# A change to a kernel

A Trainium2 kernel in Tile. Each change is traced through the code before it is run; then its result is given, and at the end why.

## The inputs

From the reference program:

~~~python
D_MODEL = 1024
BATCH = 1
SEQ = 512
DEPTH = 2
N_POOL_LAYERS = DEPTH // 2
N_ATTN_LAYERS = DEPTH - N_POOL_LAYERS
POOL_WINDOWS = (2, 4, 8, 16)
N_POOL_GROUPS = len(POOL_WINDOWS)
POOL_GROUP_DIM = D_MODEL // N_POOL_GROUPS
BRANCHES = ((128, 1), (512, 4), (2048, 16))
N_BRANCHES = len(BRANCHES)
HEAD_DIM = 64
N_HEADS = D_MODEL // HEAD_DIM
D_ATTN = N_HEADS * HEAD_DIM
ATTN_BLOCK = 128
D_FF = 2816
CONV_WIDTH = 3
EPS = 1e-6
ADA_SCALE = 0.5
GRID_W = 64
CTX_LEN = 256
N_HEADS_A = 4
DH_A = 64
DV_A = 2 * DH_A
WIDTH_A = N_HEADS_A * DV_A
N_HEADS_B = 4
DK_B = 64
DV_B = 64
WIDTH_BK = N_HEADS_B * DK_B
WIDTH_B = N_HEADS_B * DV_B
FN_GROUPS = 4
FN_GROUP_DIM = 64
WIDTH_C = FN_GROUPS * FN_GROUP_DIM
MIX_WIDTH = WIDTH_A + WIDTH_B + WIDTH_C
PROJ_SIZES = (WIDTH_A, WIDTH_A, WIDTH_A, WIDTH_BK, WIDTH_BK, WIDTH_BK, WIDTH_B, WIDTH_B, WIDTH_C)
PROJ_WIDTH = 3 * WIDTH_A + 3 * WIDTH_BK + 2 * WIDTH_B + WIDTH_C
CONV_W = 3
Q_BLOCK = 128
CHUNK = 64
ROPE_BASE = 10000.0
def setup_inputs(seed=0):
    out = dict(first_inputs(seed))
    for name, value in second_inputs(seed + 1).items():
        if name != "x":
            out[name + "_2"] = value
    return out
def setup_inputs(seed=0):
    import zlib
    import numpy as np
    out = dict(_drawn_inputs(seed))
    spreads = {}
    factors = {'norm1_g': 3.443,
     'kv_norm_g': 6.249,
     'kv_ada_b': 8.0,
     'ffn_conv_b': 8.0,
     'norm1_w_2': 2.738,
     'lam_qk_2': 3.605,
     'subln_w_2': 4.532,
     'hgrn_norm_w_2': 8.0,
     'conv_b_2': 6.706,
     'norm2_w_2': 4.69}
    for name, (base, spread) in spreads.items():
        noise = np.random.default_rng([zlib.crc32(name.encode()), seed]).standard_normal(out[name].shape)
        drawn = base * np.exp(spread * noise) if base else spread * noise
        out[name] = __import__('jax').numpy.asarray(drawn.astype(out[name].dtype))
    for name, factor in factors.items():
        out[name] = (out[name] * factor).astype(out[name].dtype)
    return out
~~~

## The kernel

This version passes the check below. Parts that the changes do not touch are left out, as marked.

~~~python
import math
from contextlib import ExitStack, nullcontext
from itertools import zip_longest
import numpy as np
import concourse.bass as bass
import concourse.tile as tile
from concourse import mybir
from concourse._compat import with_exitstack
F32 = mybir.dt.float32
F32R = mybir.dt.float32r
U8 = mybir.dt.uint8
AF = mybir.ActivationFunctionType
ALU = mybir.AluOpType
AX = mybir.AxisListType.X
PSUM = bass.MemoryType.PSUM
P = 128
D = 1024
DT = D // P
L = 512
LC = 256
FF = 2816
JT = FF // P
EPS = 1e-6
EXP_LN = "natural_log_exp_and_others"
NX = 2
LEVELS = (64, 32, 16, 8, 4, 2, 1)
def _cols(v):
    v = np.asarray(v)
    return v.reshape(-1, P).T
def _stationary(w):
    k, n = w.shape
    return np.ascontiguousarray(
        w.reshape(k // P, P, n // P, P).transpose(2, 1, 0, 3).reshape(n // P, P, k)
    )
def _moving(w, width):
    k, n = w.shape
    return np.ascontiguousarray(
        w.reshape(k // P, P, n // width, width).transpose(2, 1, 0, 3)
        .reshape(n // width, P, k // P * width)
    )
def _rows(w):
    return np.ascontiguousarray(w.T).reshape(-1, P, w.shape[0])
def _slopes(n):
    def pow2(m):
        start = 2.0 ** (-(2.0 ** -(math.log2(m) - 3)))
        return [start ** (i + 1) for i in range(m)]
    if math.log2(n).is_integer():
        s = pow2(n)
    else:
        c = 2 ** math.floor(math.log2(n))
        s = pow2(c) + pow2(2 * c)[0::2][: n - c]
    return -np.sort(-np.asarray(s, dtype=np.float32))
def _bias_tables():
    sl = _slopes(48).reshape(3, 16)
    neg = np.float32(-1e30)
    pos = np.arange(128)
    t_nat = 4 * (pos % 32) + pos // 32
    da = (t_nat[:, None] + 128) - np.arange(256)[None]
    j = np.arange(128)
    dj = j[:, None] - j[None]
    out = np.empty((16, 128, 2, 256), np.float32)
    for h in range(16):
        out[h, :, 0] = np.where((da >= 0) & (da <= 128), -sl[0, h] * da.astype(np.float32), neg)
        out[h, :, 1, :128] = np.where(dj >= 0, -sl[1, h] * (4 * dj).astype(np.float32), neg)
        ok = (dj >= 0) & (dj % 4 == 0)
        out[h, :, 1, 128:] = np.where(ok, -sl[2, h] * (4 * dj).astype(np.float32), neg)
    return out.reshape(16, 128, 512)
def _rope_tables():
    inv = np.float32(10000.0) ** (-np.arange(0, 32, 2, dtype=np.float32) / np.float32(32))
    t = np.arange(L)
    ar = (t // 64).astype(np.float32)[:, None] * inv
    ac = (t % 64).astype(np.float32)[:, None] * inv
    ang = np.concatenate([ar, ar, ac, ac], axis=-1).T
    ang = np.concatenate([ang, ang], axis=0)
    sign = np.where(np.arange(P) % 32 < 16, -1.0, 1.0).astype(np.float32)[:, None]
    return np.cos(ang).astype(np.float32), (np.sin(ang) * sign).astype(np.float32)
def _dft(n):
    i = np.arange(n)
    ang = 2.0 * np.pi * ((i[:, None] * i[None]) % n) / n
    return np.cos(ang), np.sin(ang)
def _dft_tables():
    cl, s_l = _dft(L)
    lat = np.concatenate([_moving(cl, L), _moving(s_l, L)], axis=0)
    cc, sc = _dft(LC)
    ctx = np.concatenate([_moving(cc, LC), _moving(sc, LC)], axis=2)
    c6, s6 = _dft(64)
    blk = np.zeros((P, 4, P))
    for s, n in ((0, L), (1, LC)):
        f = 1.0 / math.sqrt(n * 64)
        for b in (0, 64):
            blk[b:b + 64, 2 * s, b:b + 64] = c6 * f
            blk[b:b + 64, 2 * s + 1, b:b + 64] = -s6 * f
    return (lat.astype(np.float32), ctx[0].astype(np.float32),
            blk.reshape(P, 4 * P).astype(np.float32))
def _level_masks():
    i = np.arange(P)
    out = [np.eye(P)]
    for h in LEVELS[1:]:
        same = (i[:, None] // (2 * h)) == (i[None] // (2 * h))
        out.append(same & ((i[:, None] // h) != (i[None] // h)))
    return np.ascontiguousarray(np.stack(out, axis=1).astype(np.float32).reshape(P, 7 * P))
class Vecs:
    def __init__(self):
        self.at, self.parts, self.n = {}, [], 0
    def add(self, name, v):
        c = _cols(v)
        self.at[name] = (self.n, c.shape[1])
        self.parts.append(c)
        self.n += c.shape[1]
    def array(self):
        return np.ascontiguousarray(np.concatenate(self.parts, axis=1).astype(np.float32))
def _pack(i):
    i = {k: np.asarray(v) for k, v in i.items()}
    v = Vecs()
    v.add("eps", np.full(P, EPS, np.float32))
    v.add("one", np.ones(P, np.float32))
    v.add("ada_b", i["ada_b"])
    v.add("kv_ada_b", i["kv_ada_b"])
    v.add("b_ada_2", i["b_ada_2"])
    for n in ("norm1_g", "norm2_g", "kv_norm_g", "final_g", "norm1_w_2", "norm2_w_2", "final_norm_w_2",
              "pool_scale", "ffn_conv_w", "ffn_conv_b", "conv_w_2", "conv_b_2", "subln_w_2", "lb_param_2"):
        v.add(n, i[n])
    v.add("hgrn", np.concatenate([i["hgrn_norm_w_2"]] * 2, axis=1))
    a = {"vecs": v.array()}
    a["x"] = np.ascontiguousarray(i["x"][0].T.reshape(DT, P, L))
    a["ctx"] = np.ascontiguousarray(i["ctx_2"][0].T.reshape(DT, P, LC))
    a["c"] = np.ascontiguousarray(np.broadcast_to(i["c"].reshape(1, D), (P, D)))
    a["c2"] = np.stack([i["c_2"].reshape(D), i["c_ctx_2"].reshape(D)])
    a["lam"] = np.ascontiguousarray(np.broadcast_to(i["lam_qk_2"].reshape(1, -1), (P, 512)))
    a["ada0"] = _rows(i["ada_w"][0])
    a["ada1"] = _rows(i["ada_w"][1])
# ... lines 132 to 134 left out
    a["pin"] = _stationary(i["pool_w_in"][0])
    a["pgrp"] = np.concatenate([_stationary(i["pool_w_grp"][0][g]) for g in range(4)], axis=0)
    a["pout"] = _stationary(i["pool_w_out"][0])
    wkv = i["w_kv"].reshape(D, 2, 3, D)
    a["wk"] = _stationary(wkv[:, 0].reshape(D, 3 * D))
    a["wv"] = _stationary(wkv[:, 1].reshape(D, 3 * D))
    a["wq"] = _stationary(i["attn_w_q"][0])
    a["wo"] = _stationary(i["attn_w_o"][0])
    for l in range(2):
        a[f"up{l}"] = _stationary(i["ffn_w_up"][l])
        a[f"down{l}"] = _stationary(i["ffn_w_down"][l])
        w = i["w_in_2"][l]
        st = np.concatenate([w[:, 0:1024], w[:, 1536:2304], w[:, 2560:2816]], axis=1)
        a[f"in{l}"] = _stationary(st)
        a[f"inv{l}"] = _moving(np.concatenate([w[:, 2304:2560], w[:, 2816:3072], w[:, 1024:1536]], axis=1), 256)
        a[f"fnet{l}"] = _stationary(i["w_fnet_2"][l])
        a[f"out{l}"] = _stationary(i["w_out_2"][l])
# ... lines 152 to 155 left out
    a["dftl"], a["dftc"], a["dftb"] = _dft_tables()
    a["lmask"] = _level_masks()
    cnt = np.ones((4, 16), np.float32)
    for g, w in enumerate((2, 4, 8, 16)):
        cnt[g, :w] = np.float32(w) / np.arange(1, w + 1, dtype=np.float32)
    a["cnt"] = np.ascontiguousarray(np.broadcast_to(cnt.reshape(1, 64), (P, 64)))
    bd = np.kron(np.eye(2), np.ones((64, 64)))
# ... lines 163 to 165 left out
class Kern:
    def __init__(self, ctx, tc, aps, at, out):
        self.tc, self.nc, self.a, self.at, self.out = tc, tc.nc, aps, at, out
        nc = self.nc
        pool = lambda name, bufs, **k: ctx.enter_context(tc.tile_pool(name=name, bufs=bufs, reuse_waits="tile", **k))
        self.cst = pool("cst", 1)
        self.wp = pool("wp", 3)
        self.wk = pool("wk", 2)
        self.psum = None
        self.bg, self.bg_rate, self.bg_due = [], 0.0, 0.0
        self.last_silu = self.hold = None
        c = self.cst
        nv = aps["vecs"].shape[1]
        self.vecs = c.tile([P, nv], F32, name="vecs")
        nc.sync.dma_start(self.vecs, aps["vecs"])
        mats = c.tile([P, 2 * P], F32, name="mats")
        nc.sync.dma_start(mats, aps["mats"])
        self.ident = mats[:, 0:P]
        self.bdmask = mats[:, P:2 * P]
        self.ones, self.bones = (c.tile([P, P], F32R, name=n) for n in ("ones", "bones"))
        nc.vector.tensor_scalar(self.ones, self.ident, 0.0, 1.0, op0=ALU.mult, op1=ALU.add)
        nc.vector.tensor_copy(self.bones, self.bdmask)
    def v(self, name, j=None, n=1):
        o, m = self.at[name]
        if j is None:
            return self.vecs[:, o:o + m]
        return self.vecs[:, o + j:o + j + n]
    def behind(self):
        return nullcontext() if self.hold is None else self.tc.issue_after(self.hold.ins)
    def exp_tables(self):
        if self.last_silu is not None:
            with self.tc.issue_after(self.last_silu.ins):
                self.nc.scalar.preload_act_table_set(EXP_LN)
            self.last_silu = None
    def banks(self, **sizes):
        if self.psum:
            self.psum[0].__exit__(None, None, None)
        cm = self.tc.tile_pool(name="ps", bufs=1, reuse_waits="tile", space=PSUM)
        self.psum = cm, cm.__enter__(), sizes
    def bank(self, name="pa", tag="a"):
        _, pool, sizes = self.psum
        n, m = sizes[tag]
        return pool.tile([P, 512 * m], F32, tag=tag, name=name, bufs=n)
    def wprep(self, src, pool=None, eng=None, bufs=2):
        nc = self.nc
        self.run_bg()
        r = self.wp.tile([P, 1024], F32, tag="wr", name="wr", bufs=2)
# ... lines 213 to 217 left out
        if pool is None:
            hi = self.wp.tile([P, 1024], F32R, tag="wh", name="wh")
            lo = self.wp.tile([P, 1024], F32R, tag="wl", name="wl")
        else:
            hi, lo = (pool.tile([P, 1024], F32R, tag=t, name=t, bufs=bufs) for t in ("wxh", "wxl"))
# ... lines 223 to 225 left out
    def mm3(self, ps, whi, wlo, hhi, hlo, first, last):
        mm = self.nc.tensor.matmul
        mm(ps, whi, hhi, start=first, stop=False)
        mm(ps, whi, hlo, start=False, stop=False)
        mm(ps, wlo, hhi, start=False, stop=last)
    def acc(self, ps, W, H, cols, ks=None):
        n = len(H)
        for k in range(n) if ks is None else ks:
            self.mm3(ps, *stationary(W, k), H[k][0][:, cols], H[k][1][:, cols], k == 0, k == n - 1)
    def split(self, src, hi, lo):
        self.nc.scalar.activation(hi, src, AF.Copy)
        self.nc.vector.tensor_tensor(lo, src, hi, op=ALU.subtract)
    def gemv_chunk(self, w, chunk, jobs):
        nc = self.nc
        for t in range(4 * chunk, 4 * chunk + 4):
            r = self.gp.tile([P, D], F32, tag="ada", name="ada", bufs=3)
            nc.sync.dma_start(r, w[t])
            for q, (cond, _, mod) in enumerate(jobs):
                o = r if q == len(jobs) - 1 else self.gp.tile([P, D], F32, tag="adao", name="adao", bufs=1)
# ... lines 245 to 251 left out
    def pace(self, jobs, calls, start=0):
        self.bg = jobs
        self.bg_rate = 4.0 * len(jobs) / calls
        self.bg_due = -start * self.bg_rate
    def run_bg(self, all=False):
        self.bg_due += self.bg_rate
        while self.bg and (all or self.bg_due >= 1.0):
            self.bg_due -= 1.0
            with self.tc.high_priority(-100):
                done = next(self.bg[0], self) is self
            if done:
                self.bg.pop(0)
    def gain(self, name, g, sc):
        t = self.cst.tile([P, sc.shape[-1]], F32, name=name)
        self.nc.vector.scalar_tensor_tensor(t, sc, 1.0, g, op0=ALU.add, op1=ALU.mult)
        return t
    def stat_new(self, n):
        return self.wk.tile([P, 256], F32, tag=f"st{n}", name=f"st{n}", bufs=1)
    def stat_add(self, a, src, first, eng=None, scale=1.0):
        nc = self.nc
        if first:
            nc.scalar.activation(a, src, AF.Square, scale=scale)
        else:
            t = self.wk.tile([P, 256], F32, tag="sq", name="sq")
            nc.scalar.activation(t, src, AF.Square, scale=scale)
            (eng or nc.vector).tensor_tensor(a, a, t, op=ALU.add)
    def sums(self, a, ones, n, ps=None):
        nc = self.nc
        hi = self.wk.tile([P, n], F32R, tag=f"rhi{n}", name="rhi", bufs=1)
        lo = self.wk.tile([P, n], F32R, tag=f"rlo{n}", name="rlo", bufs=1)
        self.split(a, hi, lo)
        if ps is None:
            ps = self.bank("prs", "s")[:, :n]
        nc.tensor.matmul(ps, ones, hi, start=True, stop=False)
        self.last_sum = nc.tensor.matmul(ps, ones, lo, start=False, stop=True)
        return ps
    def rstd(self, a, ones, dim, n, out=None, plus=None, ps=None):
# ... lines 289 to 291 left out
        v = self.wk.tile([P, n], F32, tag=f"rv{n}", name="rv", bufs=1)
        y = self.wk.tile([P, n], F32, tag=f"ry{n}", name="ry", bufs=1)
        r = self.wk.tile([P, n], F32, tag="rstd", name="rstd") if out is None else out
# ... lines 295 to 305 left out
    def modulate(self, src, A, B, rstd, hi, lo):
        nc = self.nc
        n = src.shape[-1]
        t = self.wk.tile([P, 256], F32, tag="mt", name="mt", bufs=3)[:, :n]
        nc.vector.scalar_tensor_tensor(t, src, A, rstd, op0=ALU.mult, op1=ALU.mult)
        nc.scalar.activation(hi, t, AF.Identity, bias=B)
        self.last_lo = nc.vector.scalar_tensor_tensor(lo, t, B, hi, op0=ALU.add, op1=ALU.subtract)
    def resid(self, x, ps, gate):
        self.nc.vector.scalar_tensor_tensor(x, ps, gate, x, op0=ALU.mult, op1=ALU.add)
def hl(pool, name, n, tag=None, bufs=1):
    if not isinstance(tag, tuple):
        tag = ((tag or name) + "h", (tag or name) + "l")
    return tuple(pool.tile([P, n], F32R, tag=t, name=f"{name}{q}", bufs=bufs) for t, q in zip(tag, "hl"))
def both(pool, name, n, tag=None, skip=48):
    t = pool.tile([P, 2 * n + (64 if skip else 0)], F32R, tag=tag or name, name=name, bufs=1)
    return t[:, skip:skip + n], t[:, skip + n:skip + 2 * n]
class Seg:
    def __init__(self, n):
        self.n = n
        self.groups = [(s, 256) for s in range(0, n, 256)]
        self.x = self.H = None
    def new_h(self, pool):
        if self.n == 256:
            pool.tile([P, 48], F32, tag="hpad", name="hpad")
        self.H = [hl(pool, f"h{k}_{self.n}", self.n) for k in range(DT)]
        if self.n == 256:
            pool.tile([P, 16], F32, tag="hpad2", name="hpad2")
def stationary(w, k):
    return w[0][:, k * P:(k + 1) * P], w[1][:, k * P:(k + 1) * P]
def final_part(K, segs, tail, wsrc, Hs, gates, done, more=None):
    stats, sums, started = {}, {}, set()
    early = getattr(done, "sums", None)
    due = min(10, tail * len(Hs[0]) - 1)
    def add(seg, s, m, n):
        xs = seg.x[n][:, s:s + m]
        K.stat_add(stats[seg, s][0], xs, n == 0)
        if more:
            K.stat_add(stats[seg, s][1], xs, n == 0, None, more[1](n))
    for seg in segs:
        for s, m in seg.groups:
            if done:
                stats[seg, s] = [K.stat_new(f"{seg.n}_{s}")]
                if more:
                    stats[seg, s].append(more[0].tile([P, 256], F32, name=f"more{s}"))
# ... lines 350 to 358 left out
    if tail:
        nk = len(Hs[0])
        each = max(8 // nk, 1)
        W = {}
# ... lines 363 to 381 left out
def lead_in(K, segs, outs, wsrcs, Hs, shared=False):
    W = [s if isinstance(s, tuple) else K.wprep(s) for s in wsrcs]
    for si, (seg, H) in enumerate(zip(segs, Hs)):
        for s, m in seg.groups:
            cs = slice(s, s + m)
            jobs = [(k, w, o) for k in range(DT) for w, o in zip(W, outs)]
            if shared and seg.n == 256:
                jobs = [(k, w, o) for w, o in zip(W, outs) for k in range(DT)]
            for k, w, o in jobs:
                K.mm3(o[si][:, cs], *stationary(w, k), H[k][0][:, cs], H[k][1][:, cs], k == 0, k == DT - 1)
def ffn(K, pool, segs, up, down, taps, conv, gates, stages, ring, tail, done, more=None):
    nc = K.nc
    G = {}
    Hs = [seg.H for seg in segs]
    def evac(j, outs):
        G[j] = [hl(pool, f"g{j % ring}_{seg.n}", seg.n) if seg.n == L else both(pool, f"g{j % ring}_{seg.n}", seg.n)
                for seg in segs]
        for seg, (pa, pv), (hi, lo) in zip(segs, outs, G[j]):
            n = seg.n
            ca = pool.tile([P, n], F32, tag=f"ca{n}", name="ca", bufs=2)
# ... lines 402 to 408 left out
            else:
                other = cv = pool.tile([P, n], F32, tag=f"cv{n}", name="cv", bufs=2)
# ... lines 411 to 448 left out
def pool_mixer(K, pool, seg, lead, gates, done):
    nc = K.nc
    a = K.a
    cnt = pool.tile([P, 64], F32, name="cnt", bufs=1)
    nc.sync.dma_start(cnt, a["cnt"])
    H = seg.H
# ... lines 455 to 463 left out
    def project(g):
        ps = K.bank("pi", "b")
        for t in range(2):
            W = K.wprep(a["pin"][2 * g + t])
            K.acc(ps[:, 512 * t:512 * t + 512], W, H, slice(0, L))
        return [ps[:, 512 * t:512 * t + 512] for t in range(2)]
    def pooling(g, pss):
        w = (2, 4, 8, 16)[g]
        pooled = []
        for t in range(2):
            bufs = []
            for q in range(3):
                u = pool.tile([P, 16 + L], F32, tag=f"u{q}", name=f"u{q}", bufs=2)
# ... lines 477 to 493 left out
    def mix(g, pooled):
        for t in range(2):
            n = 2 * g + t
            W = K.wprep(a["pgrp"][n])
            ps = K.bank("pg")
            K.acc(ps, W, pooled, slice(0, L))
            hi, lo = hl(pool, f"mx{n}", L)
            sc = K.v("pool_scale", n)
            nc.scalar.activation(hi, ps, AF.Copy, scale=sc)
            nc.vector.scalar_tensor_tensor(lo, ps, sc, hi, op0=ALU.mult, op1=ALU.subtract)
            mixed[n] = (hi, lo)
# ... lines 505 to 516 left out
def dilated_attention(K, pool, HK, seg, gates, done):
    nc = K.nc
    a = K.a
    H = seg.H
    def by_residue(t):
        return t.rearrange("p (j r) -> p r j", r=4)
    def halves(t):
        return t.rearrange("p (i r j) -> p i r j", i=4, r=4)
    def project(p):
# ... lines 526 to 533 left out
        def to_tokens(b):
            pt = K.bank("pv").rearrange("p (u n) -> p u n", u=4)
            for u in range(4):
                nc.tensor.transpose(pt[:, u], v[b][:, u], K.ident)
            nc.scalar.activation(v[b], pt, AF.Copy)
        for kind, b in jobs:
            if (kind, b) in pre:
                ps = pre[(kind, b)]
            else:
                W = K.wprep(a["w" + kind][b * 8 + p])
# ... lines 544 to 549 left out
            t = pool.tile([P, L], F32, tag=f"{kind}{b}", name=f"{kind}{b}", bufs=2)
# ... lines 551 to 563 left out
    def attend(p, q, k, v):
        nm = pool.tile([P, 2, 2, 4], F32, tag="nm", name="nm", bufs=2)
        den = pool.tile([P, 2, 2, 4], F32, tag="den", name="den", bufs=2)
        biases, probs = [], []
        for hh in range(2):
            biases.append(pool.tile([P, 2, 256], F32, tag="bias", name="bias", bufs=2))
            nc.sync.dma_start(biases[hh].rearrange("p a b -> p (a b)"), a["bias"][2 * p + hh])
            probs.append(pool.tile([P, 8, 256], F32, tag="pr", name="pr", bufs=2))
        for kind in range(2):
            S = [K.bank("ps", "b").rearrange("p (u c) -> p u c", u=4) for _ in range(2)]
# ... lines 574 to 590 left out
        other = pool.tile([P, 2, 2, 4], F32, tag="other", name="other", bufs=2)
# ... lines 592 to 595 left out
        m = pool.tile([P, 2, 4], F32, tag="mj", name="mj", bufs=2)
        e = pool.tile([P, 2, 2, 4], F32, tag="ej", name="ej", bufs=2)
        tot = pool.tile([P, 2, 2, 4], F32, tag="tot", name="tot", bufs=2)
# ... lines 599 to 608 left out
        cb = pool.tile([P, 2, 4], F32, tag="cb", name="cb", bufs=2)
# ... lines 610 to 612 left out
        O = K.bank("po", "s")
        started = [False, False]
        for kind in range(2):
            for u0 in (0, 2):
                ps = K.bank("pt", "b").rearrange("p (u c h n) -> p u c h n", u=2, c=2, h=2)
                pt = pool.tile([P, 2, 2, 2, P], F32, tag="pt", name="pt", bufs=2)
# ... lines 619 to 632 left out
                for u in (u0, u0 + 1):
                    for c in range(int(kind == 0 and u == 0), 2):
                        for hh in range(2):
                            rows = slice(64 * hh, 64 * hh + 64)
                            if kind == 0:
                                vv = v[0][:, u - 1 + c, rows]
                                o = O[rows].rearrange("p (r j) -> p r j", r=4)[:, :, 32 * u:32 * u + 32]
                            else:
                                vv = v[1 + c][:, u, rows]
                                o = O[rows, 128 * u:128 * u + 128]
                            nc.tensor.matmul(o, vv, pt[:, u - u0, c, hh], start=not started[hh],
                                             stop=(kind == 1 and u == 3 and c == 1))
                            started[hh] = True
        if p < 6:
            hi, lo = hl(pool, f"o{p % 2}", L)
# ... lines 648 to 651 left out
    def out_part(first, n, outs, done):
        final_part(K, [seg], 8 if done else 0, lambda t: a["wo"][t][:, first * P:(first + n) * P], [outs], gates, done)
    cur = project(0)
    outs = []
# ... lines 656 to 664 left out
class Mixer:
    def __init__(self, K, seg, li, is_ctx, pool, keep):
        self.K, self.nc, self.seg, self.n, self.li = K, K.nc, seg, seg.n, li
        self.is_ctx, self.pool, self.qpool, self.keep = is_ctx, pool, pool, keep
        self.nb = seg.n // P
        self.only_state = is_ctx and li == 1
        self.q, self.k, self.hg = {}, {}, {}
        nc = K.nc
        self.va = self.cos = None
    def values_pool(self, pool):
        self.kvpool = pool
        if not self.is_ctx:
            nc = self.nc
            self.cos = pool.tile([P, L], F32, name="cos")
            self.sin = pool.tile([P, L], F32, name="sin")
            nc.sync.dma_start(self.cos, self.K.a["cos"])
            nc.sync.dma_start(self.sin, self.K.a["sin"])
        self.va = pool.tile([P, self.nb, 512], F32, name=f"va{self.n}")
        if self.is_ctx:
            self.keep["va"] = self.va
    def out(self, name, pool=None):
        return (pool or self.pool).tile([P, self.n], F32, tag=name, name=name, bufs=1)
    def begin(self, tmp, other=None):
        K, li, nc, seg = self.K, self.li, self.nc, self.seg
        a = K.a
        self.tmp = tmp
        self.cat = {}
        if other:
            self.lmask = other.lmask
            if li == 1:
                self.ln0, self.lb = other.ln0, other.lb
        else:
            self.lmask = self.pool.tile([P, 7, P], U8, name="lmask")
            flat = self.lmask.rearrange("p a b -> p (a b)")
            for c in (slice(0, 448), slice(448, 896)):
                raw = tmp.tile([P, L], F32, tag="gu", name="lmraw", bufs=2)
                nc.sync.dma_start(raw[:, :448], a["lmask"][:, c])
                nc.gpsimd.tensor_copy(flat[:, c], raw[:, :448])
            if li == 1:
                self.bound_logs()
        self.ih = self.pool.tile([P, self.nb, 256], F32, tag="ih", name="ih", bufs=1)
    @staticmethod
    def lead(mixers, order, pool, own):
        K, li = mixers[0].K, mixers[0].li
        ws = [K.wprep(K.a[f"in{li}"][n], *((pool, None, own) if i < own else ())) for i, n in enumerate(order)]
        for m in mixers:
# ... lines 711 to 713 left out
            else:
                outs = [[K.bank("pj")] for _ in range(2)]
                if len(ws) > 2:
                    b = K.bank("pj", "b")
                    outs += [[b[:, 512 * i:512 * i + 512]] for i in range(len(ws) - 2)]
            lead_in(K, [m.seg], outs, ws, [m.seg.H], shared=True)
            for n, o in zip(order, outs):
                m.evac(n, o[0])
    @staticmethod
    def project_all(mixers, order):
        K, li = mixers[0].K, mixers[0].li
        a = K.a
        for n in order:
            if isinstance(n, int):
                W = K.wprep(a[f"in{li}"][n])
# ... lines 729 to 734 left out
            W = [K.wprep(src[:, h * 1024:(h + 1) * 1024]) for h in range(2)]
            for m in mixers:
                m.moving(n, W)
    def project(self, order):
        Mixer.project_all([self], order)
    def moving(self, n, W):
        K, nc, seg = self.K, self.nc, self.seg
        if n == "uf":
            self.uf = [both(self.pool, f"uf{t}", self.n, f"zz{t}", 0) for t in range(2)]
        for blk in range(self.nb):
            s = slice(128 * blk, 128 * blk + 128)
            ps = K.bank("pv")[:, :256]
            for kt in range(DT):
                hh, lo = seg.H[kt]
                w = W[kt // 4]
                ws = slice((kt % 4) * 256, (kt % 4) * 256 + 256)
                nc.tensor.matmul(ps, hh[:, s], w[0][:, ws], start=kt == 0, stop=False)
                nc.tensor.matmul(ps, hh[:, s], w[1][:, ws], start=False, stop=False)
                nc.tensor.matmul(ps, lo[:, s], w[0][:, ws], start=False, stop=kt == DT - 1)
            if n == "uf":
                for t in range(2):
                    K.split(ps[:, 128 * t:128 * t + 128], self.uf[t][0][:, s], self.uf[t][1][:, s])
            elif n == "ih":
                nc.scalar.activation(self.ih[:, blk], ps, AF.Copy)
            else:
                h = int(n[2])
                nc.scalar.activation(self.va[:, blk, 256 * h:256 * h + 256], ps, AF.Copy)
    def evac(self, n, ps):
        K, nc = self.K, self.nc
        if n < 8:
# ... lines 765 to 768 left out
            elif self.is_ctx:
                t = self.k[h] = self.keep["k", h] = self.kvpool.tile([P, self.n], F32, name=f"kc{h}")
# ... lines 771 to 775 left out
            raw = self.tmp.tile([P, L], F32, tag="gu", name="rraw", bufs=2)
            rot = self.tmp.tile([P, L], F32, tag="gs", name="rrot", bufs=2)
# ... lines 778 to 789 left out
        if name == "og":
            u = self.tmp.tile([P, self.n], F32, tag="gu", name="gu", bufs=2)
# ... lines 792 to 797 left out
    def bound_logs(self):
        K, nc = self.K, self.nc
        l0, l1 = K.v("lb_param_2", 0, 4), K.v("lb_param_2", 4, 4)
        m, e0, e1, self.ln0, self.lb = (self.pool.tile([P, 4], F32, name=f"lb{q}") for q in range(5))
        nc.vector.tensor_tensor(m, l0, l1, op=ALU.max)
        nc.vector.tensor_tensor(e0, l0, m, op=ALU.subtract)
        nc.vector.tensor_tensor(e1, l1, m, op=ALU.subtract)
        nc.scalar.activation(e0, e0, AF.Exp)
        nc.scalar.activation(e1, e1, AF.Exp)
        nc.vector.tensor_tensor(e0, e0, e1, op=ALU.add)
        nc.scalar.activation(e0, e0, AF.Ln)
        nc.vector.tensor_tensor(m, m, e0, op=ALU.add)
        nc.vector.tensor_tensor(self.ln0, l0, m, op=ALU.subtract)
        nc.vector.tensor_tensor(self.lb, l1, m, op=ALU.subtract)
        nc.scalar.activation(self.lb, self.lb, AF.Exp)
    def gates_of(self, name, pr, ps):
        K, nc, n = self.K, self.nc, self.n
        z = self.tmp.tile([P, n], F32, tag="gs", name="gz", bufs=2)
        u, a = (self.tmp.tile([P, n], F32, tag="gu", name="gu", bufs=2) for _ in range(2))
        nc.scalar.activation(z, ps, AF.Copy)
        nc.scalar.activation(u, z, AF.Abs)
        nc.scalar.activation(u, u, AF.Exp, scale=-1.0)
# ... lines 820 to 822 left out
        if ("kz", pr) not in self.hg:
            for q in ("kz", "zz"):
                self.hg[q, pr] = self.pool.tile([P, 2 * n], F32, tag=f"{q}{pr}", name=f"{q}{pr}", bufs=1)
        back = name == "zb"
        D, C, X, Y = (self.hg[q, pr][:, o:o + n] for q in ("kz", "zz") for o in (0, n))
        half = lambda t, odd: t.rearrange("p (g two) -> p g two", two=2)[:, :, odd]
        if self.li == 0:
            for odd in range(2):
# ... lines 831 to 840 left out
    def scores(self, pr, pool):
        K, nc, nb, n = self.K, self.nc, self.nb, self.n
        kz, XY = self.hg["kz", pr], self.hg["zz", pr]
        lo, up = slice(0, n), slice(n, 2 * n)
        queries = not self.only_state
        w = 2 * n if queries else n
        own = "c" if self.is_ctx else ""
        out = None
        def products(kt, qt, h):
            S = K.bank("ph", "b").rearrange("p (h u c) -> p h u c", h=2, u=4)[:, :, :nb]
            for c in range(nb):
                cs = slice(c * P, c * P + P)
                for hh in range(2):
                    rows = slice(64 * hh, 64 * hh + 64)
                    nc.tensor.matmul(S[:, hh, c], kt[rows, cs], qt[rows, cs], start=True, stop=True)
            if h == 0:
                nc.scalar.activation(out, S, AF.Copy)
            elif h >= 32:
                for b in range(128 // h):
                    r, c = slice(h * b, h * b + h), slice(h * (b ^ 1), h * (b ^ 1) + h)
                    nc.scalar.activation(out[r, :, :, c], S[r, :, :, c], AF.Copy)
            else:
                mk = self.lmask[:, LEVELS.index(h), None, :].to_broadcast([P, nb, P])
                for hh in range(2):
                    nc.vector.copy_predicated(out[:, hh], mk, S[:, hh])
        def view(t, part, h):
            m = 4 if h < 64 else 2
            part = {4: (slice(0, 4, 3), slice(1, 3)), 2: (slice(0, 1), slice(1, 2))}[m][part]
            return t.rearrange("p (g m h) -> p g m h", m=m, h=h)[:, :, part]
        def each(t, part, h):
            r = view(t, part, 1) if h < 64 else t.rearrange("p (g m h) -> p g m h", m=2, h=1)[:, :, slice(part, part + 1)]
            return r.to_broadcast(list(r.shape[:3]) + [h])
        def decays(XY, h):
            m = 4 if h < 64 else 2
            n1 = n // h
            r = pool.tile([P, n1], F32, tag=f"{own}xy{h}", name="xy", bufs=1 if h < 64 else 2)
            pairs = r.rearrange("p (q g m) -> p q g m", q=2, m=m // 2)
            X, Y = XY[:, 0:n1], XY[:, n1:2 * n1]
            for q, (x, y) in enumerate(((X, Y), (Y, X))):
                nc.vector.tensor_tensor(pairs[:, q], each(x, 0, h)[:, :, :, 0], each(y, 1, h)[:, :, :, 0], op=ALU.mult)
            return r
        new = lambda: pool.tile([P, w], F32, tag=f"{own}cq", name="cq", bufs=2)
        mult = lambda o, x, y: nc.vector.tensor_tensor(o, x, y, op=ALU.mult)
        D, C, X, Y = kz[:, lo], kz[:, up], XY[:, lo], XY[:, up]
        if queries:
            qh = self.hg["qh", pr]
            out = pool.tile([P, 2, nb, P], F32, tag=f"{own}at", name="at", bufs=1)
            t = new()
            ks, Cq = t[:, lo], t[:, up]
            nc.vector.tensor_tensor(ks, C, D, op=ALU.add)
            products(ks, qh, 0)
            mult(Cq, qh, X)
            products(C, Cq, 1)
        r = new()
        mult(view(r[:, lo], 0, 1), view(C, 0, 1), each(X, 1, 1))
        nc.scalar.activation(view(r[:, lo], 1, 1), view(D, 1, 1), AF.Copy)
        mult(view(D, 1, 1), view(C, 1, 1), each(X, 0, 1))
        if queries:
# ... lines 899 to 902 left out
        XY = decays(XY, 1)
        D = kz[:, 0:w]
        for h in LEVELS[-2::-1]:
            C = r
# ... lines 907 to 909 left out
            mult(view(r, 0, h), view(C, 0, h), each(XY[:, :w // h], 1, h))
            nc.scalar.activation(view(r, 1, h), view(D, 1, h), AF.Copy)
            mult(view(D, 1, h), view(C, 1, h), each(XY[:, :w // h], 0, h))
            XY = decays(XY, h)
        m = n // P
        return out, (r[:, lo], D[:, lo]), (D[:, up], r[:, up]) if queries else None, (XY[:, m:2 * m], XY[:, 0:m])
    def recur(self, pr, pool, kd, etot):
        K, nc, nb = self.K, self.nc, self.nb
        states = {}
        for d, order in enumerate((range(nb), range(nb - 1, -1, -1))):
            prev = None if self.is_ctx else self.keep["S", pr, d]
            order = list(order)
            if not self.is_ctx:
                states[d, order[0]] = prev
                order.pop()
            m = len(order)
            pt = K.bank("pt", "s")[:, :m * P]
            for i, c in enumerate(order):
                nc.tensor.transpose(pt[:, i * P:i * P + P], kd[d][:, c * P:c * P + P], K.ident)
            kT = pool.tile([P, 3 * P], F32, tag="kT", name="kT", bufs=1)[:, :m * P]
            nc.scalar.activation(kT, pt, AF.Copy)
            pd = K.bank("pds", "s")[:, :m * P].rearrange("p (c t) -> p c t", t=P)
            for i, c in enumerate(order):
                nc.tensor.matmul(pd[:, i], kT[:, i * P:i * P + P], self.ih[:, c, 128 * pr:128 * pr + 128], start=True, stop=True)
            dS = pool.tile([P, 3, P], F32, tag="dS", name="dS", bufs=1)[:, :m]
            nc.vector.tensor_tensor(dS, pd, K.bdmask[:, None, :].to_broadcast([P, m, P]), op=ALU.mult)
            for i, c in enumerate(order):
                if i + 1 == m and self.is_ctx:
                    S = self.keep["S", pr, d] = self.keep["pool"].tile([P, P], F32, name=f"S{pr}{d}")
                else:
                    S = pool.tile([P, P], F32, tag=f"S{d}{c}{self.n}", name=f"S{d}{c}")
# ... lines 941 to 947 left out
    def hgrn_pair(self, pr, pool):
        K, nc, li, n, nb = self.K, self.nc, self.li, self.n, self.nb
# ... lines 950 to 953 left out
        O = K.bank("ph", "s")[:, :n]
        for hh in range(2):
# ... lines 956 to 963 left out
        osb = pool.tile([P, L], F32, tag="osb", name="osb", bufs=1)[:, :n]
# ... lines 965 to 967 left out
        for s in range(0, n, 256):
            cs = slice(s, s + 256)
            sq = K.wk.tile([P, 256], F32, tag="sq", name="osq")
# ... lines 971 to 975 left out
    def fourier(self, pool):
        K, nc, li, n = self.K, self.nc, self.li, self.n
# ... lines 978 to 980 left out
        two = lambda name, m, i: hl(pool, name, m, tag=(tags[i], tags[i + 1]))
        dr = pool.tile([P, 2 * P], F32, tag=tags[0], name="dftr", bufs=1)
# ... lines 983 to 986 left out
        if self.is_ctx:
            Wc = K.wprep(a["dftc"])
            F = lambda f, kt: tuple(w[:, f * 512 + kt * 256:f * 512 + kt * 256 + 256] for w in Wc)
        y = {}
        for f in range(2):
            ps = [K.bank("pf")[:, :n] for _ in range(2)]
            for kt in range(self.nb):
                if self.is_ctx:
                    W = F(f, kt)
                else:
                    if kt % 2 == 0:
                        Wl = K.wprep(a["dftl"][f][:, kt * 512:kt * 512 + 1024])
                    W = tuple(w[:, (kt % 2) * 512:(kt % 2) * 512 + 512] for w in Wl)
# ... lines 1000 to 1011 left out
        for t in range(2):
            W = K.wprep(a[f"fnet{li}"][t])
# ... lines 1014 to 1017 left out
    def lam(self, pool):
        K, nc, li = self.K, self.nc, self.li
        t = self.tmp.tile([P, L], F32, tag="gu", name="lam", bufs=2)
        nc.sync.dma_start(t, K.a["lam"])
        v = t.rearrange("p (l a b d) -> p l a b d", l=2, a=2, b=2)
        pr = pool.tile([P, 2, 64], F32, name="lampr")
        s = pool.tile([P, 2], F32, name="lams")
        self.neg_lam = pool.tile([P, 1], F32, name="neglam")
        nc.vector.tensor_tensor(pr, v[:, li, :, 0], v[:, li, :, 1], op=ALU.mult)
        nc.vector.tensor_reduce(s, pr, axis=AX, op=ALU.add)
# ... lines 1028 to 1031 left out
        self.subln = pool.tile([P, 1], F32, name="subln")
        nc.vector.tensor_scalar(self.subln, K.v("subln_w_2", li), 1.0 - lam_init, None, op0=ALU.mult)
    def attend(self, h, pool):
        K, nc, n, nb = self.K, self.nc, self.n, self.nb
# ... lines 1036 to 1041 left out
        for qb in range(nb):
            qs = slice(qb * P, qb * P + P)
            den = pool.tile([P, 2], F32, tag="aden", name="aden", bufs=4)
            p0, p1 = pr = [pool.tile([P, nk], F32, tag=f"p{c}", name=f"p{c}", bufs=2) for c in range(2)]
            for c in range(2):
                rows = slice(64 * c, 64 * c + 64)
                S = K.bank("pS", "b")
# ... lines 1049 to 1052 left out
                m = pool.tile([P, 1], F32, tag="am", name="am", bufs=4)
# ... lines 1054 to 1059 left out
            at = pool.tile([P, nk], F32, tag="aT", name="aT", bufs=2)
            if qb % 2 == 0:
                O = K.bank("pO", "s")[:, :256]
# ... lines 1063 to 1073 left out
            ob = pool.tile([P, 256], F32, tag="aob", name="aob", bufs=2)
            nc.scalar.activation(ob, O, AF.Copy)
            sq = pool.tile([P, 256], F32, tag="asq", name="asq", bufs=1)
# ... lines 1077 to 1082 left out
        else:
            hi = self.pool.tile([P, n], F32R, tag=("qh0", "qh1", "og0", "og1")[h], name=f"att{h}h", bufs=1)
            if h == 0:
                self.att_lo = self.pool.tile([P, 2 * n], F32R, tag="ih", name="att01l", bufs=1)
            lo = self.att_lo[:, h * n:h * n + n] if h < 2 else self.tmp.tile([P, n], F32R, tag="gu", name=f"att{h}l", bufs=2)
# ... lines 1088 to 1090 left out
    def finish(self, gates, done):
        K, w = self.K, self.K.a[f"out{self.li}"]
        seg = self.seg
        late = 4
        first = [k for k in range(8) if not 4 - late <= k < 4]
        final_part(K, [seg], 0, lambda n: [w[n][:, 0:(4 - late) * P], w[n][:, 4 * P:8 * P]] if late < 4 else w[n][:, 4 * P:8 * P],
                   [[self.cat[k] for k in first]], gates, None)
        final_part(K, [seg], 2, lambda n: w[n][:, (4 - late) * P:4 * P],
                   [[self.cat[k] for k in range(4 - late, 4)]], gates, done)
@with_exitstack
def fused_blocks(ctx, tc, aps, at, out):
    K = Kern(ctx, tc, aps, at, out)
    K.banks(a=(2, 1), s=(2, 1), b=(2, 2))
    nc = K.nc
    cst = K.cst
    class Stack:
        def __init__(self, side):
            self.side, self.open_ = side, []
        def push(self, name):
            cm = tc.tile_pool(name=name, bufs=1, reuse_waits="tile", side=self.side)
            p = cm.__enter__()
            self.open_.append(cm)
            return p
        def pop(self, n=1):
            for _ in range(n):
                self.open_.pop().__exit__(None, None, None)
    left, right = Stack("left"), Stack("right")
    mods = [cst.tile([P, 48], F32, name=f"mod{l}") for l in range(2)]
    kvmod = cst.tile([P, 16], F32, name="kvmod")
    mods2 = [cst.tile([P, 48], F32, name=f"mod2{l}") for l in range(2)]
    cmods2 = [cst.tile([P, 48], F32, name=f"cmod2{l}") for l in range(2)]
    dram = ctx.enter_context(tc.tile_pool(name="dram", bufs=1, space=bass.MemoryType.DRAM))
    def job(key, chunk, jobs):
        return K.gemv_chunk(aps[key], chunk, jobs)
    def jobs1(l):
        return [(rows["c"], K.v("ada_b", 48 * l, 48), mods[l])]
    def jobs2(l, chunk):
        r = [(rows["c2"], K.v("b_ada_2", 48 * l, 48), mods2[l])]
        if l == 0 or chunk < 4:
            r.append((rows["cc2"], K.v("b_ada_2", 48 * l, 48), cmods2[l]))
        return r
    gains = {}
    def gain(name, g, sc):
        def f():
            if name not in gains:
                gains[name] = K.gain(name, g, sc)
            return gains[name]
        return f
    lat, con = Seg(L), Seg(LC)
    def new_x(pool, seg):
        seg.x = [pool.tile([P, seg.n], F32, name=f"x{i}_{seg.n}") for i in range(DT)]
    def norm(seg, s, r, targets):
        for H, A, B in targets:
            for k in range(DT):
                K.modulate(seg.x[k][:, s:s + 256], A[:, k:k + 1], B[:, k:k + 1], r,
                           H[k][0][:, s:s + 256], H[k][1][:, s:s + 256])
    def plain_norm(seg, targets):
        for s, m in seg.groups:
            st = K.stat_new(f"{seg.n}_{s}")
            for i in range(DT):
                K.stat_add(st, seg.x[i][:, s:s + m], i == 0)
            norm(seg, s, K.rstd(st, K.ones, D, 256), targets)
    def grouped(f):
        def done(seg, sums):
            rs = [K.rstd(None, K.ones, D, 256, ps=ps) for ps in sums]
            for (s, m), r in zip(seg.groups, rs):
                f(seg, s, r)
            K.hold = K.last_lo
        done.sums = lambda st: K.sums(st[0], K.ones, 256)
        return done
    right.push("pad").tile([P, 48], F32, name="pad")
    hlp = right.push("hl")
    new_x(right.push("x"), lat)
    K.gp = left.push("gp0")
    pm = left.push("pm")
    def together(*jobs):
        for _ in zip_longest(*jobs):
            pass
    def load_x(i):
        nc.sync.dma_start(lat.x[i], aps["x"][i])
    rows = {"c": K.gp.tile([P, D], F32, name="row_c")}
# ... lines 1172 to 1176 left out
    c2 = K.gp.tile([2, D], F32, name="c2")
    nc.sync.dma_start(c2, aps["c2"])
    K.last_silu = nc.scalar.activation(c2, c2, AF.Silu)
    rows2 = dram.tile([2, D], F32, name="rows2")
    K.exp_tables()
    def load_rows():
        for q, n in enumerate(("c2", "cc2")):
            rows[n] = K.gp.tile([P, D], F32, name=f"row_{n}")
            nc.sync.dma_start(rows[n], rows2[q:q + 1, :].to_broadcast([P, D]))
# ... lines 1186 to 1189 left out
    ones = pm.tile([P, P], F32, name="ones32")
    nc.gpsimd.memset(ones, 1.0)
    ps = K.bank("prs", "s")
    for i in range(DT):
        sq = pm.tile([P, 16 + L], F32, tag="u0", name="sq0", bufs=2)[:, :L]
# ... lines 1195 to 1197 left out
    def first_half(h):
        A = K.gain(f"A10{h}", K.v("norm1_g", 4 * h, 4), mods[0][:, 8 + 4 * h:12 + 4 * h])
        for (s, m), r in zip(lat.groups, stats):
            for k in range(4 * h, 4 * h + 4):
                K.modulate(lat.x[k][:, s:s + m], A[:, k - 4 * h:k - 4 * h + 1], mods[0][:, k:k + 1], r,
                           lat.H[k][0][:, s:s + m], lat.H[k][1][:, s:s + m])
# ... lines 1204 to 1210 left out
    def to_ffn(A, B):
        def done(seg, s, r):
            if s == 0:
                seg.new_h(hlp)
            norm(seg, s, r, [(seg.H, A(), B)])
        return grouped(done)
# ... lines 1217 to 1219 left out
    K.run_bg(all=True)
# ... lines 1221 to 1223 left out
    HK = []
    rs = {}
    def to_attention(seg, s, r):
        if s == 0:
            seg.new_h(hlp)
            HK.extend(hl(hkp, f"hk{k}", L) for k in range(DT))
        rs[s] = r
        norm(seg, s, r, [(HK, gain("Akv", K.v("kv_norm_g"), kvmod[:, 8:16])(), kvmod)])
        if s:
            for q in (0, s):
                norm(seg, q, rs[q], [(seg.H, gain("A11", K.v("norm1_g", 8, DT), mods[1][:, 8:16])(), mods[1])])
# ... lines 1235 to 1237 left out
    K.run_bg(all=True)
# ... lines 1239 to 1246 left out
    K.gp = left.push("gp1")
# ... lines 1248 to 1250 left out
    def first_context():
        con.new_h(hcp)
        plain_norm(con, [(con.H, gain("C10", K.v("norm1_w_2", 0, DT), cmods2[0][:, 8:16])(), cmods2[0])])
        yield
    K.pace([job("ada20", c, jobs2(0, c)) for c in range(4)] + [first_context()] +
           [job("ada20", c, jobs2(0, c)) for c in range(4, 12)], 70, 0)
    xcd = [dram.tile([P, LC], F32, name=f"xcd{i}") for i in range(DT)]
    xd = [dram.tile([P, L], F32, name=f"xd{i}") for i in range(DT)]
    final_r = {}
    def to_second(seg, sums):
        seg.new_h(hlp)
        A = K.cst.tile([P, DT], F32, name="B10")
# ... lines 1263 to 1265 left out
        for (s, m), (ps, pm) in zip(seg.groups, sums):
            e = fp.tile([P, 256], F32, name=f"eps{s}")
# ... lines 1268 to 1271 left out
        for (s, m), (ps, _) in zip(seg.groups, sums):
            final_r[s] = K.rstd(None, K.ones, D, 256, out=hcp.tile([P, 256], F32, name=f"final{s}"), ps=ps)
    def both_sums(st):
        ps = K.bank("prs", "s")
        return [K.sums(t, K.ones, 256, ps[:, 256 * i:256 * i + 256]) for i, t in enumerate(st)]
    to_second.sums = both_sums
# ... lines 1278 to 1280 left out
    K.run_bg(all=True)
    left.pop(2)
    for li in range(2):
# ... lines 1284 to 1288 left out
        def load_x(pool, tiles):
            for i in tiles:
                lat.x[i] = pool.tile([P, L], F32, name=f"x{i}_{L}")
                nc.sync.dma_start(lat.x[i], xd[i])
                if not last:
                    for s, m in lat.groups:
                        xs = lat.x[i][:, s:s + m]
                        nc.vector.scalar_tensor_tensor(xs, xs, K.v("final_g", i), final_r[s], op0=ALU.mult, op1=ALU.mult)
        def first_x():
            lat.x = [None] * DT
            load_x(right.push(f"xa{li}"), range(NX))
        M = Mixer(K, lat, li, False, left.push(f"mo{li}"), keep)
        tmp = left.push(f"mt{li}")
# ... lines 1302 to 1304 left out
        C = Mixer(K, con, li, True, left.push(f"co{li}"), keep)
# ... lines 1306 to 1309 left out
        both = [C, M]
# ... lines 1311 to 1319 left out
        else:
# ... lines 1321 to 1343 left out
            for i in range(0, DT, 2):
                t = tmp.tile([P, L], F32, tag=("gu", "gs")[i // 4], name=f"xc{i}", bufs=2)
# ... lines 1346 to 1387 left out
        def to_last(seg, s, r, li=li):
            if s == 0:
                seg.new_h(hlp)
            norm(seg, s, r, [(seg.H, gain(f"B2{li}", K.v("norm2_w_2", 8 * li, DT), mods2[li][:, 32:40])(),
                               mods2[li][:, 24:32])])
        M.finish(lambda g, n: mods2[li][:, 16 + n:17 + n], grouped(to_last))
        left.pop(4)
        K.gp = left.push(f"gp2{li}")
# ... lines 1396 to 1398 left out
            def to_next(seg, s, r):
                if s == 0:
                    seg.new_h(hlp if seg is lat else hcp)
                m = mods2[1] if seg is lat else cmods2[1]
                with tc.high_priority(-200 if seg is lat else 0):
                  norm(seg, s, r, [(seg.H, gain(f"B11{seg.n}", K.v("norm1_w_2", 8, DT), m[:, 8:16])(), m)])
        else:
            op = left.push("out")
            def to_next(seg, s, r):
                for k in range(DT):
                    o = op.tile([P, 256], F32, tag="o", name="o", bufs=4)
                    nc.vector.scalar_tensor_tensor(o, seg.x[k][:, s:s + 256], K.v("final_norm_w_2", k), r,
                                                   op0=ALU.mult, op1=ALU.mult)
                    nc.sync.dma_start(out[k][:, s:s + 256], o)
# ... lines 1413 to 1415 left out
        K.run_bg(all=True)
# ... lines 1417 to 1420 left out
def kernel(**inputs):
    import concourse.bacc as _bacc
    from concourse.bass_utils import run_bass_kernel_spmd as _run
    arrays, at = _pack(inputs)
    nc = _bacc.Bacc("TRN2", target_bir_lowering=False, num_devices=1)
    feed, aps = {}, {}
    for name, v in arrays.items():
        feed[f"in_{name}"] = v
        aps[name] = nc.dram_tensor(f"in_{name}", v.shape, mybir.dt.from_np(v.dtype), kind="ExternalInput").ap()
    out = nc.dram_tensor("out_0", (DT, P, L), F32, kind="ExternalOutput").ap()
# ... lines 1431 to 1435 left out
~~~

## The check

Each version is built for the chip and then run in the instruction-level simulator with its race detector on. The run must end, and the outputs must be finite and agree with the reference within bounds. A version can fail by a data race, a semaphore race, a deadlock, NaN or inf, wrong values, a read of memory that it has not written, or a refusal by the build. The simulator fills memory that was never written with NaN and refuses most reads of bytes that still belong to an earlier tile. Tile gives a tile its slot at its first write; tiles of one tag take their slots in the order in which the code first writes them, while other ready work may be reordered; a deadlock over slots is found when the kernel is built.

## Change 1, to the kernel above

~~~diff
--- before.py
+++ after.py
@@ -98,7 +98,9 @@
     for h in LEVELS[1:]:
         same = (i[:, None] // (2 * h)) == (i[None] // (2 * h))
         out.append(same & ((i[:, None] // h) != (i[None] // h)))
-    return np.ascontiguousarray(np.stack(out, axis=1).astype(np.float32).reshape(P, 7 * P))
+    m = np.stack(out, axis=1)
+    m = np.concatenate([m[b:b + 64, :, b:b + 64] for b in (0, 64)], axis=0)
+    return np.ascontiguousarray(m.astype(np.float32).reshape(P, 7 * 64))
 class Vecs:
     def __init__(self):
         self.at, self.parts, self.n = {}, [], 0
@@ -694,12 +696,10 @@
             if li == 1:
                 self.ln0, self.lb = other.ln0, other.lb
         else:
-            self.lmask = self.pool.tile([P, 7, P], U8, name="lmask")
-            flat = self.lmask.rearrange("p a b -> p (a b)")
-            for c in (slice(0, 448), slice(448, 896)):
-                raw = tmp.tile([P, L], F32, tag="gu", name="lmraw", bufs=2)
-                nc.sync.dma_start(raw[:, :448], a["lmask"][:, c])
-                nc.gpsimd.tensor_copy(flat[:, c], raw[:, :448])
+            self.lmask = self.pool.tile([P, 7, 64], U8, name="lmask")
+            raw = tmp.tile([P, L], F32, tag="gu", name="lmraw", bufs=2)
+            nc.sync.dma_start(raw[:, :448], a["lmask"])
+            nc.gpsimd.tensor_copy(self.lmask.rearrange("p a b -> p (a b)"), raw[:, :448])
             if li == 1:
                 self.bound_logs()
         self.ih = self.pool.tile([P, self.nb, 256], F32, tag="ih", name="ih", bufs=1)
@@ -847,22 +847,27 @@
         own = "c" if self.is_ctx else ""
         out = None
         def products(kt, qt, h):
-            S = K.bank("ph", "b").rearrange("p (h u c) -> p h u c", h=2, u=4)[:, :, :nb]
+            S = K.bank("ph", "b").rearrange("p (h u c) -> p h u c", h=2, c=64)[:, :, :nb]
             for c in range(nb):
-                cs = slice(c * P, c * P + P)
-                for hh in range(2):
-                    rows = slice(64 * hh, 64 * hh + 64)
-                    nc.tensor.matmul(S[:, hh, c], kt[rows, cs], qt[rows, cs], start=True, stop=True)
+                for b in (0, 64):
+                    ks = slice(c * P + b, c * P + b + 64)
+                    qs = ks if h < 64 else slice(c * P + 64 - b, c * P + 128 - b)
+                    for hh in range(2):
+                        rows = slice(64 * hh, 64 * hh + 64)
+                        nc.tensor.matmul(S[b:b + 64, hh, c], kt[rows, ks], qt[rows, qs], start=True, stop=True)
             if h == 0:
-                nc.scalar.activation(out, S, AF.Copy)
-            elif h >= 32:
-                for b in range(128 // h):
-                    r, c = slice(h * b, h * b + h), slice(h * (b ^ 1), h * (b ^ 1) + h)
-                    nc.scalar.activation(out[r, :, :, c], S[r, :, :, c], AF.Copy)
+                nc.scalar.activation(near, S, AF.Copy)
+            elif h == 32:
+                for b in range(4):
+                    r, c = slice(32 * b, 32 * b + 32), slice(32 * (b & 1 ^ 1), 32 * (b & 1 ^ 1) + 32)
+                    nc.scalar.activation(near[r, :, :, c], S[r, :, :, c], AF.Copy)
+            elif h == 64:
+                for b in (0, 64):
+                    nc.scalar.activation(out[b:b + 64, :, :, 64 - b:128 - b], S[b:b + 64], AF.Copy)
+                    nc.scalar.activation(out[b:b + 64, :, :, b:b + 64], near[b:b + 64], AF.Copy)
             else:
-                mk = self.lmask[:, LEVELS.index(h), None, :].to_broadcast([P, nb, P])
-                for hh in range(2):
-                    nc.vector.copy_predicated(out[:, hh], mk, S[:, hh])
+                mk = self.lmask[:, LEVELS.index(h), None, None, :].to_broadcast([P, 2, nb, 64])
+                nc.vector.copy_predicated(near, mk, S)
         def view(t, part, h):
             m = 4 if h < 64 else 2
             part = {4: (slice(0, 4, 3), slice(1, 3)), 2: (slice(0, 1), slice(1, 2))}[m][part]
@@ -885,6 +890,7 @@
         if queries:
             qh = self.hg["qh", pr]
             out = pool.tile([P, 2, nb, P], F32, tag=f"{own}at", name="at", bufs=1)
+            near = pool.tile([P, 2, nb, 64], F32, tag="cnear" if self.is_ctx else "osb", name="near", bufs=1)
             t = new()
             ks, Cq = t[:, lo], t[:, up]
             nc.vector.tensor_tensor(ks, C, D, op=ALU.add)
~~~

### Trace

1. Hunks.
- Hunk 1, `_level_masks`: keeps only the two diagonal 64×64 blocks, so the array goes from [128, 896] to [128, 448].
- Hunk 2, `begin`: `lmask` becomes U8 [P, 7, 64], with one DMA into `raw[:, :448]` (tag "gu") and one GpSimd copy.
- Hunk 3, `products`: `S` (tag "b", two banks) is viewed with `c=64`. There are four 64×64 matmuls per chunk. The evacuation goes to `near` for h<64 and to `out` at h=64. One `copy_predicated` replaces two.
- Hunk 4: new tile `near` [P, 2, nb, 64] F32, tag "osb" (latent) or "cnear" (context), bufs=1.

2. Mask. `m` is [128, 7, 128]. Rows 0-63 take `m[0:64, :, 0:64]` and rows 64-127 take `m[64:128, :, 64:128]`, giving [128, 7, 64], and 7·64 = 448. The list is the identity, then h = 32, 16, 8, 4, 2, 1 at indices 1 to 6. `LEVELS.index(h)` gives 16→2 and 1→6, as before. For h ≤ 32 the term `same` confines true entries to blocks of 2h ≤ 64, so the cut loses none. The DMA source [128, 448] matches `raw[:, :448]`, and the copy fills all 448 bytes per partition of `lmask`. The removed second trip takes one "gu" allocation with it and no ordering that another tile needs. Lines 163 to 165 of `_pack` are left out.

3. PSUM view. If tag "b" is (2, 2), the tile has 1024 fp32 columns. With h=2 and c=64, u = 8. Head `hh` starts at column 512·hh, which is its own bank. For the latent (nb=4), chunk c covers columns 64c to 64c+63, so 0-255 of each bank. For the context (nb=2) it covers 0-127. `S` has shape [128, 2, nb, 64].

4. Matmuls, h<64, c=0. For b=0, ks = qs = 0:64, and hh=0 writes `S[0:64, 0, 0]` from `kt[0:64, 0:64]`. hh=1 writes `S[0:64, 1, 0]` from `kt[64:128, 0:64]`. For b=64, ks = qs = 64:128, with output on partitions 64-127. For c=2, b=64: ks = 320:384. For c=3, b=64: ks = 448:512, inside n=512. K=64, M=64 and N=64, operands start at partition 0 or 64, and the output starts at 0 or 64. All of these are legal tile positions.

5. Do two row tiles write one bank? The row tile follows `rows`, which depends on hh, and the bank also depends on hh. Bank 0 receives only row tile 0 and bank 1 only row tile 64. The two values of b are different column tiles on disjoint partitions. The Trainium skill, PSUM — Partial Sum Buffer, states that column tiles may share a bank and row tiles may not, so this arrangement is allowed. Each matmul has `start=True, stop=True`. The start clears bits, not data, and nothing accumulates afterwards. Every element of `S` is written on each call.

6. Matmuls, h=64. For b=0, ks = cP:cP+64 and qs = cP+64:cP+128. For b=64, ks = cP+64:cP+128 and qs = cP:cP+64. For c=3, b=0: qs = 448:512. The copy `out[0:64, :, :, 64:128] ← S[0:64]` and `out[64:128, :, :, 0:64] ← S[64:128]` places the blocks where the old `r, c` pair with `b ^ 1` placed them. Shapes are [64, 2, nb, 64] on both sides.

7. h=0. The old copy filled all of `out`, and later levels overwrote everything off the diagonal. The new copy fills all of `near`, which makes it the first write of `near`, ahead of `products(C, Cq, 1)`. `near[p, hh, c, j]` stands for the old `out[p, hh, c, 64·(p//64) + j]`.

8. h=32. In Python `&` binds tighter than `^`, so `b & 1 ^ 1` is `(b & 1) ^ 1`, giving 1, 0, 1, 0 for b = 0 to 3. The old columns `32·(b ^ 1)` were 32, 0, 96, 64. Taken inside the 64-block these are 32, 0, 32, 0, and they agree with the new values. Partition starts 0, 32, 64 and 96 each cover one quadrant.

9. Is `out` complete before its readers? `LEVELS[-2::-1]` runs 2, 4, 8, 16, 32, 64, so 64 comes last and `near` is finished when it is copied. The four copies cover the four 64×64 quarters of `out`. The `products` call inside that loop is in lines 907 to 909, which are left out. The old branch `h >= 32` with `128 // h` served both 32 and 64. The copy from `near[b:b + 64]` is SBUF to SBUF on ScalarE on the same partitions, and Tile orders it after the VectorE writes.

10. The `copy_predicated`. The operands are `near` in SBUF, `mk` in SBUF and `S` as the single PSUM input. All start at partition 0. The free patterns are:
- `S`: steps 512, 64, 1 with counts 2, nb, 64.
- `mk`: steps 0, 0, 1.
- `near`: contiguous.

The Trainium skill, SBUF — State Buffer, describes an operand as a start address with step/count pairs in a 4-D layout. It does not give the dimension limit for this opcode. The inner two of `S` can fold into one. `S` spans two banks in one VectorE read, and the Trainium skill, Advanced Engine Details and Errata, states that trn2 allows a single instruction to read several banks. A builder refusal of the 4-D mask is possible but is not shown by any printed line. The VectorE neighbours are the `mult` calls on SBUF tiles starting at partition 0, so no input starts in another quadrant.

11. Does tag "osb" with bufs=1 form a cycle? Latent `near` is 2·4·64·4 = 2048 bytes, the same as `osb` [P, 512] F32. The order for pair 0 is: `near` first written at h=0, last read at h=64 by the copies into `out`, then released. `osb` is written from `O`, which needs `out`. For pair 1, `near` waits for the release of the first `osb`, whose readers are in the loop over `s` in `hgrn_pair`. A cycle needs `near` of pair 1 to be written in code before a reader of the `osb` of pair 0. In `hgrn_pair` the gap at lines 950 to 953 precedes `O` and `osb`, and no printed line splits the function. Whether the results outlive it through `osb` is in lines 971 to 975, which are left out.

12. Context against latent. The context's `hgrn_pair` also allocates "osb", while its `near` uses "cnear". If the code wrote the context's `osb` between the latent h=0 and h=64, a wait would arise. It would clear only if the latent levels did not need that result. `scores` has no `yield` in its printed lines, so its writes are contiguous in code order. For li=1, `only_state` makes `queries` false for the context, and the printed `products` calls sit under `if queries`.

13. Space. "cnear" adds 2·2·64·4 = 1024 bytes and `lmask` drops from 896 to 448 bytes, a net growth of at most 576 bytes per partition. The total cannot be formed from the printed lines.

14. Weighing. Indices, masks and block placement reproduce the old `out` exactly, every read has a writer, and the banks follow row tiles. No fault is certain. The possible faults, in the order they would be met, are a build refusal of the 4-D `copy_predicated` or of the added space, then a slot cycle on "osb". The riskiest new access is the reuse of "osb" by `near`. It is closed by `nc.scalar.activation(out[b:b + 64, :, :, b:b + 64], near[b:b + 64], AF.Copy)`, the last read of `near`, which precedes any use of `out` and hence the write of `osb`. The forecast is a pass.

Verdict before the run: it passes the check (chance of passing: 66 in 100).

### Result

The version passed the check. It also gave the right result on a Trainium2 chip.

## Why change 1 passed

A near version failed with a data race:

~~~text
PsumBankConflict: PSUM bank conflict (core 0): PE WRITE(ph_13010) and the earlier PE WRITE(ph_13010) both use PSUM bank 2, partitions 0-31, and nothing orders them: the earlier instruction is PE instruction #6991 and engine PE is only synchronized with PE instructions through #6963. PSUM collision: two Tensor Engine matmuls from different row tiles (stationary operands at SBUF partitions 0 and 64, tiling mode 64x64) write the same PSUM bank quadrant (partitions 0-63 and 0-63) without ordering. The PE array runs different row tiles of one tiling mode concurrently; on trn2 this is NRT error 1004 (PSUM_COLLISION) at 4 or more fp32 columns per matmul and silently wrong sums at 1-2 columns.
[cut]
~~~

From that version to this one:

~~~diff
--- before.py
+++ after.py
@@ -848,5 +848,5 @@
         out = None
         def products(kt, qt, h):
-            S = K.bank("ph", "b")[:, :2 * nb * 64].rearrange("p (h u c) -> p h u c", h=2, u=nb)
+            S = K.bank("ph", "b").rearrange("p (h u c) -> p h u c", h=2, c=64)[:, :, :nb]
             for c in range(nb):
                 for b in (0, 64):
@@ -867,7 +867,6 @@
                     nc.scalar.activation(out[b:b + 64, :, :, b:b + 64], near[b:b + 64], AF.Copy)
             else:
-                mk = self.lmask[:, LEVELS.index(h), None, :].to_broadcast([P, 2 * nb, 64])
-                flat = lambda t: t.rearrange("p h u c -> p (h u) c")
-                nc.vector.copy_predicated(flat(near), mk, flat(S))
+                mk = self.lmask[:, LEVELS.index(h), None, None, :].to_broadcast([P, 2, nb, 64])
+                nc.vector.copy_predicated(near, mk, S)
         def view(t, part, h):
             m = 4 if h < 64 else 2
~~~

The change could most easily have broken in the PSUM layout of `S`. In `products` the two values of `hh` take their stationary operands from `kt[rows, ks]` at partitions 0 and 64, which are different row tiles, and they are issued back to back onto the same output partitions `b:b + 64`. The deciding rule is the one that step 5 cites: different row tiles may not write one bank at once, while column tiles on disjoint partitions may. The message states the same rule for row tiles.

The line that keeps it right is `K.bank("ph", "b").rearrange("p (h u c) -> p h u c", h=2, c=64)[:, :, :nb]`. It splits all 1024 columns first, so u = 8 and `hh` steps 512 fp32 columns, one bank. The kernel before the change had the same step with `u=4`.

The near version cut the tile first, `[:, :2 * nb * 64]`, which is 512 columns for nb = 4 and 256 for nb = 2. Both heads then lie in the tile's first bank. That is the message: two writes of ph_13010 into bank 2, with stationary operands at partitions 0 and 64, tiling mode 64x64, output partitions 0-63. The stationary partitions make the pair hh = 0 and hh = 1, and the output partitions make it b = 0; the message does not give the chunk c. The near version on a chip: not run.

The trace in hindsight. Steps 3 and 5 decided it: head `hh` at column 512·hh, one row tile per bank, which is what the near version lost. Step 3 assumed "b" = (2, 2), which is what the printed `K.banks(a=(2, 1), s=(2, 1), b=(2, 2))` sets; the near failure shows that the 512-column step between the heads matters. Steps 9, 11 and 12 rested on left-out lines, and step 12 assumed the h = 64 `products` call is skipped for `only_state`. Step 14 ranked the reuse of "osb" as riskiest, while the near run failed on the bank layout. The result settles the open doubts: the build took the `copy_predicated` with the [P, 2, nb, 64] mask and the added space (at most 576 bytes per partition by step 13), found no slot cycle on "osb", and the chip gave the right result.

To carry over. When a change shrinks or repacks a PSUM tile that receives matmuls whose stationary operands start at different partitions, compute the column offset of each row tile's output and check that each row tile keeps a 512-column bank of its own. Slicing before the `rearrange` changes that step where the outer count stays fixed, as `h=2` does here.
